# A change to a kernel

A Trainium2 kernel in Tile for eight cores. Each change is traced through the code before it is run; then its result is given, and at the end why.

## The reference

~~~python
import jax, jax.numpy as jnp
from jax import lax
import numpy as np
D_MODEL = 2048
BATCH = 1
SEQ = 256
DEPTH = 2
CHUNK = 64
N_MIXERS = 2
N_HEADS = 16
HEAD_DIM = D_MODEL // N_HEADS
Q_BLOCK = 128
SGU_CHUNK = 128
SGU_WIDTH = D_MODEL
SGU_GROUPS = 16
SGU_GROUP_DIM = SGU_WIDTH // SGU_GROUPS
D_FF = 4 * D_MODEL
N_FOX = (DEPTH + 1) // 2
N_SGU = DEPTH // 2
EPS = 1e-6
NEG_INF = -1e30
kernel_name = "fox_gmlp_interleaved_hybrid"
def rmsnorm(x, g):
    xf = x.astype(jnp.float32)
    y = xf * lax.rsqrt(jnp.mean(xf * xf, axis=-1, keepdims=True) + EPS)
    return (y * g.astype(jnp.float32)).astype(x.dtype)
def forgetting_attention(h, w_in, b_f, g_q, g_k, w_out):
    B, S, _ = h.shape
    proj = h @ w_in
    q, k, v, f_logit = jnp.split(proj, [D_MODEL, 2 * D_MODEL, 3 * D_MODEL], axis=-1)
    q = q.reshape(B, S, N_HEADS, HEAD_DIM)
    k = k.reshape(B, S, N_HEADS, HEAD_DIM)
    v = v.reshape(B, S, N_HEADS, HEAD_DIM)
    q = rmsnorm(q, g_q).astype(jnp.float32) * (HEAD_DIM ** -0.5)
    k = rmsnorm(k, g_k).astype(jnp.float32)
    log_f = jax.nn.log_sigmoid((f_logit + b_f).astype(jnp.float32))
    c = jnp.cumsum(log_f, axis=1).transpose(0, 2, 1)
    outs = []
    for i in range(S // Q_BLOCK):
        q0 = i * Q_BLOCK
        kend = q0 + Q_BLOCK
        qb = q[:, q0:kend]
        kb = k[:, :kend]
        vb = v[:, :kend]
        s = jnp.einsum('bqhd,bkhd->bhqk', qb, kb)
        s = s + (c[:, :, q0:kend, None] - c[:, :, None, :kend])
        q_pos = q0 + jnp.arange(Q_BLOCK)
        k_pos = jnp.arange(kend)
        mask = k_pos[None, :] <= q_pos[:, None]
        s = jnp.where(mask[None, None], s, NEG_INF)
        p = jax.nn.softmax(s, axis=-1)
        outs.append(jnp.einsum('bhqk,bkhd->bqhd', p.astype(vb.dtype), vb))
    o = jnp.concatenate(outs, axis=1).reshape(B, S, D_MODEL)
    return o @ w_out
def spatial_gating(h, w_in, b_in, g_v, w_s, b_s, w_out):
    B, S, _ = h.shape
    uv = jax.nn.gelu(h @ w_in + b_in)
    u, v = jnp.split(uv, 2, axis=-1)
    n_chunks = S // SGU_CHUNK
    v = v.reshape(B, n_chunks, SGU_CHUNK, SGU_GROUPS, SGU_GROUP_DIM)
    v = rmsnorm(v, g_v)
    tril = jnp.tril(jnp.ones((SGU_CHUNK, SGU_CHUNK), dtype=bool))
    w_causal = jnp.where(tril[None], w_s, jnp.zeros_like(w_s))
    mixed = jnp.einsum('gts,bnsgd->bntgd', w_causal, v)
    mixed = mixed + b_s.T[None, None, :, :, None]
    gated = u * mixed.reshape(B, S, SGU_WIDTH)
    return gated @ w_out
def squared_relu_mlp(h, w1, w2):
    a = jax.nn.relu(h @ w1)
    return (a * a) @ w2
def setup_float32(seed: int = 0) -> dict:
    key = jax.random.key(0)
    ks = jax.random.split(key, 20)
    f32 = jnp.float32
    d_in = D_MODEL ** -0.5
    x = jax.random.normal(ks[0], (BATCH, SEQ, D_MODEL), f32)
    g_mix = 1.0 + 0.05 * jax.random.normal(ks[1], (DEPTH, D_MODEL), f32)
    g_mlp = 1.0 + 0.05 * jax.random.normal(ks[2], (DEPTH, D_MODEL), f32)
    fox_w_in = d_in * jax.random.normal(ks[3], (N_FOX, D_MODEL, 3 * D_MODEL + N_HEADS), f32)
    fox_b_f = jnp.linspace(2.0, 6.0, N_HEADS, dtype=f32)[None, :] + 0.1 * jax.random.normal(ks[4], (N_FOX, N_HEADS), f32)
    fox_g_q = 1.0 + 0.05 * jax.random.normal(ks[5], (N_FOX, HEAD_DIM), f32)
    fox_g_k = 1.0 + 0.05 * jax.random.normal(ks[6], (N_FOX, HEAD_DIM), f32)
    fox_w_out = d_in * jax.random.normal(ks[7], (N_FOX, D_MODEL, D_MODEL), f32)
    sgu_w_in = d_in * jax.random.normal(ks[8], (N_SGU, D_MODEL, 2 * SGU_WIDTH), f32)
    sgu_b_in = 0.02 * jax.random.normal(ks[9], (N_SGU, 2 * SGU_WIDTH), f32)
    sgu_g_v = 1.0 + 0.05 * jax.random.normal(ks[10], (N_SGU, SGU_GROUPS, SGU_GROUP_DIM), f32)
    sgu_w_s = 0.5 * SGU_CHUNK ** -0.5 * jax.random.normal(ks[11], (N_SGU, SGU_GROUPS, SGU_CHUNK, SGU_CHUNK), f32)
    sgu_b_s = 1.0 + 0.1 * jax.random.normal(ks[12], (N_SGU, SGU_GROUPS, SGU_CHUNK), f32)
    sgu_w_out = SGU_WIDTH ** -0.5 * jax.random.normal(ks[13], (N_SGU, SGU_WIDTH, D_MODEL), f32)
    mlp_w1 = d_in * jax.random.normal(ks[14], (DEPTH, D_MODEL, D_FF), f32)
    mlp_w2 = 0.5 * D_FF ** -0.5 * jax.random.normal(ks[15], (DEPTH, D_FF, D_MODEL), f32)
    return {"x": x, "g_mix": g_mix, "g_mlp": g_mlp,
            "fox_w_in": fox_w_in, "fox_b_f": fox_b_f, "fox_g_q": fox_g_q, "fox_g_k": fox_g_k, "fox_w_out": fox_w_out,
            "sgu_w_in": sgu_w_in, "sgu_b_in": sgu_b_in, "sgu_g_v": sgu_g_v, "sgu_w_s": sgu_w_s, "sgu_b_s": sgu_b_s, "sgu_w_out": sgu_w_out,
            "mlp_w1": mlp_w1, "mlp_w2": mlp_w2}
def reference_float32(x, g_mix, g_mlp, fox_w_in, fox_b_f, fox_g_q, fox_g_k, fox_w_out,
              sgu_w_in, sgu_b_in, sgu_g_v, sgu_w_s, sgu_b_s, sgu_w_out, mlp_w1, mlp_w2):
    for i in range(DEPTH):
        h = rmsnorm(x, g_mix[i])
        j = i // N_MIXERS
        if i % N_MIXERS == 0:
            x = x + forgetting_attention(h, fox_w_in[j], fox_b_f[j], fox_g_q[j], fox_g_k[j], fox_w_out[j])
        else:
            x = x + spatial_gating(h, sgu_w_in[j], sgu_b_in[j], sgu_g_v[j], sgu_w_s[j], sgu_b_s[j], sgu_w_out[j])
        h = rmsnorm(x, g_mlp[i])
        x = x + squared_relu_mlp(h, mlp_w1[i], mlp_w2[i])
    return x
_drawn_inputs = setup_float32
def setup_float32(seed=0):
    import zlib
    import numpy as np
    out = dict(_drawn_inputs(seed))
    spreads = {}
    factors = {'fox_g_q': 3.941, 'fox_g_k': 4.481, 'sgu_b_in': 5.017, 'sgu_g_v': 6.966}
    for name, (base, spread) in spreads.items():
        noise = np.random.default_rng([zlib.crc32(name.encode()), seed]).standard_normal(out[name].shape)
        drawn = base * np.exp(spread * noise) if base else spread * noise
        out[name] = __import__('jax').numpy.asarray(drawn.astype(out[name].dtype))
    for name, factor in factors.items():
        out[name] = (out[name] * factor).astype(out[name].dtype)
    return out
def setup_inputs():
    return {k: jnp.asarray(v).astype(jnp.bfloat16) for k, v in setup_float32(0).items()}
def reference(**inputs):
    out = reference_float32(**{k: v.astype(jnp.float32) for k, v in inputs.items()})
    return jax.tree.map(lambda v: v.astype(jnp.bfloat16), out)
~~~

## The kernel

This version passes the check below.

~~~python
import concourse.bass as bass
from concourse import mybir
from concourse.masks import make_identity
BF = mybir.dt.bfloat16
F32 = mybir.dt.float32
AF = mybir.ActivationFunctionType
OP = mybir.AluOpType
AX = mybir.AxisListType
RG = [list(range(8))]
ALL = ("core_a", "core_b", "hbm")
P = 128
D = 2048
KT = 16
EPS = 1e-6
NEG = -1e30
DEPTH_DMA = 4
def input_shard_spec():
    return {
        "g_mlp": (None, ALL),
        "fox_b_f": (None, ALL),
        "fox_w_out": (None, None, ALL),
        "sgu_g_v": (None, ALL, None),
        "sgu_w_s": (None, ALL, None, None),
        "sgu_b_s": (None, ALL, None),
        "sgu_w_out": (None, None, ALL),
        "mlp_w1": (None, None, ALL),
        "mlp_w2": (None, ALL, None),
    }
def kernel(tc, ins, outs):
    nc = tc.nc
    with (
        tc.sbuf_pool(name="cst", bufs=1) as cst,
        tc.sbuf_pool(name="wts", bufs=3) as wts,
        tc.sbuf_pool(name="wk", bufs=2) as wk,
        tc.psum_pool(name="acc", bufs=3) as accp,
        tc.psum_pool(name="wm", bufs=1) as wmp,
        tc.psum_pool(name="sm", bufs=4) as smp,
    ):
        def cb(shape, dt, name):
            return cst.tile(shape, dt, name=name)
        ORDER = ["o", "xg1", "a2a0", "xg2", "g", "xg3", "a2a1", "fin"]
        NQ = 4
        QW = 256 // NQ
        rbuf = [[cb([P, 8, 256], BF, f"r{i}_{c}") for i in range(3)] for c in range(2)]
        recv = {("fw", 0): cb([P, 8, 2 * KT], BF, "fw")[:]}
        for i, n in enumerate(ORDER):
            for c in range(2):
                t = rbuf[c][i % 3]
                recv[n, c] = t[:]
                if c == 1 and n in ("a2a1", "fin"):
                    del recv[n, c]
                    tq = t[:].rearrange("p a b -> p (a b)").rearrange("p (q s f) -> p q s f", q=NQ, s=8)
                    for q in range(NQ):
                        recv[f"{n}q{q}", c] = tq[:, q]
                if n.startswith("xg"):
                    del recv[n, c]
                    th = t[:].rearrange("p a b -> p (a b)").rearrange("p (j s f) -> p j s f", j=2, s=8)
                    for j in range(2):
                        recv[f"{n}h{j}", c] = th[:, j]
                    recv["s" + n, c] = cb([P, 8, 2], BF, f"r_s{n}{c}")[:]
        dmas = []
        DEP = mybir.DependencyInfo(mybir.DependencyClass.Sync, mybir.DependencyReason.DATA)
        def chain(i, small=False):
            if len(dmas) >= DEPTH_DMA:
                tc.add_manual_dep(i.ins, dmas[-DEPTH_DMA].ins.name, DEP, reason="dma depth")
            if not small:
                dmas.append(i)
        x0 = ins["x"][0]
        rows0 = cb([KT, P], BF, "rows0")
        nc.scalar.dma_start(out=rows0[:], in_=ins["g_mix"][0].rearrange("(k p) -> k p", p=P))
        gqk_r = cb([1, 2, P], BF, "gqk_r")
        bf_b = cb([P, 2], BF, "bf_b")
        fwm = cb([P, 2, KT], BF, "fwm")
        xt = []
        for c in range(2):
            xt.append(wk.tile([P, D], BF, name=f"x{c}", tag="b4", bufs=5))
        def load_x(c):
            for h in range(2):
                chain(nc.sync.dma_start(out=xt[c][:, h * 1024:(h + 1) * 1024], in_=x0[c * P:(c + 1) * P, h * 1024:(h + 1) * 1024]))
        load_x(0)
        load_x(1)
        pid = nc.sync.partition_id()
        def group():
            t = wts.tile([P, 4, 4096], BF, name="w", tag="w")
            return t
        pending = []
        PUMP = {
            ("o", 0): 3, ("xg1", 0): 30, ("a2a0", 0): 3, ("xg2", 0): 10, ("g", 0): 4, ("xg3", 0): 1000,
        }
        def release(key, gate):
            pump(PUMP.get(key, 0), gate)
        def pump(n, gate=None):
            for _ in range(min(n, len(pending))):
                i = pending.pop(0)()
                if gate is not None:
                    tc.add_manual_dep(i.ins, gate.ins.name, DEP, reason="dma gate")
                gate = None
        def load_w(t, i, src, nsplit=4, extra=()):
            k, n = src.shape[1], src.shape[2]
            tv = t[:, i, :].rearrange("p (k n) -> p k n", k=k)
            st = k // nsplit
            def piece(j):
                d = nc.sync.dma_start(out=tv[:, j * st:(j + 1) * st, :], in_=src[:, j * st:(j + 1) * st, :])
                chain(d)
                if j < len(extra):
                    chain(nc.sync.dma_start(out=extra[j][0], in_=extra[j][1]), True)
                return d
            for j in range(nsplit):
                pending.append(lambda j=j: piece(j))
            return tv
        wqv = ins["fox_w_in"][0].rearrange("(k p) n -> p k n", p=P)
        g0 = group()
        NR = 8
        rows = cb([NR, P], BF, "rows")
        xs = cb([P, 2, 256], BF, "xs")
        extra = [
            [
                (fwm[:], ins["fox_w_in"][0, bass.ds(pid * 256, 256), 6144:6160].rearrange("(k p) n -> p k n", p=P)),
                (gqk_r[:, 0, :], ins["fox_g_q"][0].unsqueeze(0)),
                (gqk_r[:, 1, :], ins["fox_g_k"][0].unsqueeze(0)),
                (bf_b[:], ins["fox_b_f"][0].partition_broadcast(P)),
            ],
            [
                (rows[0:2, :], ins["g_mlp"][0].rearrange("(k p) -> k p", p=P)),
                (rows[2:4, :], ins["g_mix"][1, bass.ds(pid * 256, 256)].rearrange("(k p) -> k p", p=P)),
                (rows[4:6, :], ins["g_mlp"][1].rearrange("(k p) -> k p", p=P)),
            ],
            [(rows[6:8, :], ins["sgu_b_s"][0])],
        ]
        w_qkv = [load_w(g0, i, wqv[:, :, bass.ds(pid * 256 + 2048 * i, 256)], extra=extra[i]) for i in range(3)]
        pump(16)
        ident = cb([P, P], BF, "ident")
        make_identity(nc, ident[:])
        ones1 = cb([P, 1], BF, "ones1")
        nc.vector.memset(ones1[:], 1.0)
        tl = cb([P, 1], F32, "tl")
        nc.scalar.activation(tl[:], ones1[:], AF.Ln)
        euler = cb([P, 4], F32, "euler")
        nc.vector.memset(euler[:], 2.718281828459045)
        mhalf = cb([P, 4], F32, "mhalf")
        nc.vector.memset(mhalf[:], -0.5)
        ones = cb([P, P], BF, "ones")
        nc.vector.memset(ones[:], 1.0)
        ucum = cb([P, P], BF, "ucum")
        nc.gpsimd.affine_select(out=ucum[:], in_=ones[:], pattern=[[1, P]], compare_op=OP.is_ge, fill=0.0, base=0, channel_multiplier=-1)
        zer = cb([P, P], BF, "zer")
        nc.vector.memset(zer[:], 0.0)
        pidg = nc.gpsimd.partition_id()
        pidv = nc.vector.partition_id()
        mask = cb([P, P], BF, "mask")
        nc.gpsimd.affine_select(out=mask[:], in_=zer[:], pattern=[[-1, P]], compare_op=OP.is_ge, fill=NEG, base=0, channel_multiplier=1)
        rD = float(D) ** 0.5
        rH = float(P) ** 0.5
        wg_ps = wmp.tile([P, 3, P], F32, name="warm")
        warm_ps, gqk_ps = wg_ps[:, 0, :], wg_ps[:, 1:3, :]
        gt0 = cb([P, KT], F32, "gt0")
        gt = cb([P, NR], F32, "gt")
        gqk = cb([P, 2, P], F32, "gqk")
        def warm(n):
            for _ in range(n):
                nc.tensor.matmul(warm_ps, lhsT=ones[:], rhs=ones[:], start=True, stop=True)
        def setup_g0():
            t = smp.tile([P, KT], BF, name="sm_g0", tag="sm")
            nc.tensor.transpose(t[:], rows0[:], ident[0:KT, 0:KT])
            nc.vector.tensor_scalar(gt0[:], t[:], rD, None, OP.mult)
        def setup_gqk():
            nc.tensor.matmul(gqk_ps, lhsT=ones[0:1, :], rhs=gqk_r[:], start=True, stop=True)
            return gqk_ps
        def setup_gqk2(t):
            nc.vector.tensor_scalar(gqk[:, 0, :], t[:, 0, :], rH * float(P) ** -0.5, None, OP.mult)
            nc.vector.tensor_scalar(gqk[:, 1, :], t[:, 1, :], rH, None, OP.mult)
        def setup_gt():
            t = smp.tile([P, NR], BF, name="sm_gt", tag="sm")
            nc.tensor.transpose(t[:], rows[:], ident[0:NR, 0:NR])
            nc.vector.tensor_scalar(gt[:, 0:6], t[:, 0:6], rD, None, OP.mult)
            nc.vector.tensor_copy(gt[:, 6:8], t[:, 6:8])
        w_fo = load_w(g0, 3, ins["fox_w_out"][0].rearrange("(k p) n -> p k n", p=P))
        gv_b = cb([P, 2, P], BF, "gv_b")
        bin_b = cb([P, 2, 256], BF, "bin_b")
        ws = cb([P, 2, P], BF, "ws")
        sgu_consts = [
            (gv_b[:], ins["sgu_g_v"][0].partition_broadcast(P)),
            (bin_b[:], ins["sgu_b_in"][0].rearrange("(s n) -> s n", s=2)[:, bass.ds(pid * 256, 256)].partition_broadcast(P)),
            (ws[:], ins["sgu_w_s"][0].rearrange("g t s -> t g s")),
        ]
        def load_mlp(l):
            v1 = ins["mlp_w1"][l].rearrange("(k p) n -> p k n", p=P)
            v2 = ins["mlp_w2"][l].rearrange("(k p) n -> p k n", p=P)
            ga = group()
            a = [load_w(ga, t, v1[:, :, t * 256:(t + 1) * 256]) for t in range(4)]
            gb = group()
            b = [load_w(gb, t, v2[:, :, t * 512:(t + 1) * 512]) for t in range(4)]
            bv = gb[:].rearrange("p t (k d f) -> p t k d f", k=8, d=2)
            return a, b, bv
        gvb = cb([P, 2, P], F32, "gvb")
        wsT = cb([P, 2, P], BF, "wsT")
        def setup_sgu():
            nc.vector.tensor_scalar(gvb[:], gv_b[:], rH, None, OP.mult)
            wsT_ps = smp.tile([P, 2, P], BF, name="sm_ws", tag="sm")
            for g in range(2):
                nc.tensor.transpose(wsT_ps[:, g, :], ws[:, g, :], ident[:])
            nc.vector.tensor_copy(wsT[:], wsT_ps[:])
            for g in range(2):
                nc.gpsimd.affine_select(out=wsT[:, g, :], in_=wsT[:, g, :], pattern=[[1, P]], compare_op=OP.is_ge, fill=0.0, base=0, channel_multiplier=-1)
        w_mlp = [load_mlp(0), None]
        siv = ins["sgu_w_in"][0].rearrange("(k p) n -> p k n", p=P)
        gs = group()
        w_si = [None, None]
        for i, sl in enumerate((1, 0)):
            w_si[sl] = load_w(gs, i, siv[:, :, bass.ds(pid * 256 + 2048 * sl, 256)], extra=sgu_consts if i == 0 else ())
        w_so = load_w(gs, 2, ins["sgu_w_out"][0].rearrange("(k p) n -> p k n", p=P))
        w_mlp[1] = load_mlp(1)
        pump(6)
        all_recv = [t[:] for r in rbuf for t in r] + [t for k, t in recv.items() if k[0][0] == "s" or k[0] == "fw"]
        kT = cb([P, 2, 256], BF, "kT")
        v_all = cb([P, 2, 256], BF, "v_all")
        sp_all = cb([P, 2, 2, 2], BF, "sp_all")
        res = [None, None]
        with tc.collective(replica_groups=RG, shared_outs=all_recv, sems=len(recv)) as cc:
            sem = {k: cc.sems[i] for i, k in enumerate(recv)}
            def exchange(key, src):
                dst = recv[key]
                if key[0].startswith("a2a"):
                    n = cc.remote_dma_broadcast_einops(dst, src, remote_sem=sem[key], rearrange="R p S f -> S p R f")
                else:
                    n = cc.remote_dma_broadcast_einops(dst, src, remote_sem=sem[key], repeat="R p f -> S p R f")
                cc.wait_inc(sem[key], n, acquire=[dst])
                return dst
            def copy_xs(c):
                nc.gpsimd.tensor_copy(xs[:, c, :], xt[c][:, bass.ds(pidg * 256, 256)])
            def stage_res(c):
                t = smp.tile([P, 2, P], BF, name="sm_xr", tag="sm")
                for j in range(2):
                    nc.tensor.transpose(t[:, j, :], xs[:, c, j * P:(j + 1) * P], ident[:])
                hi = wk.tile([P, 2, P], BF, name=f"hi{c}")
                nc.scalar.copy(hi[:], t[:])
                res[c] = [hi]
            def mean_sq(ss, name):
                e = wk.tile([P, 1], F32, name="e" + name)
                nc.vector.tensor_scalar(e[:], ss, D * EPS, None, OP.add)
                return e
            def rsqrt(x, name, n=1):
                r = wk.tile([P, n], F32, name=name)
                nc.gpsimd.tensor_tensor(r[:], x, mhalf[:, 0:n], OP.pow)
                return r
            bulk = []
            busy = []
            R = {}
            def add(g):
                bulk.append(g)
                return g
            def fill(us, w=0.0):
                if busy:
                    return
                busy.append(1)
                while us > 0 and bulk:
                    t = next(bulk[0], None)
                    if t is None:
                        bulk.pop(0)
                    else:
                        us -= t
                busy.pop()
                warm(int(min(us, w) / 0.066))
            def until(g):
                while g in bulk:
                    fill(0.001)
            def run(g):
                for _ in g:
                    pass
            def stage_xs(c):
                ss2 = wk.tile([P, 2], F32, name="ss2")
                junk = wk.tile([P, 2, 1024], BF, name="junk", tag="b4", bufs=5)
                R["ss2", c] = ss2
                for h in range(2):
                    xh = xt[c][:, h * 1024:(h + 1) * 1024]
                    nc.scalar.activation(junk[:, h, :], xh, AF.Square, accum_out=ss2[:, h:h + 1])
            def stage_e(c):
                e = wk.tile([P, 1], F32, name="e0")
                nc.vector.scalar_tensor_tensor(e[:], R["ss2", c][:, 0:1], D * EPS, R["ss2", c][:, 1:2], OP.add, OP.add)
                R["e", c] = e
                R["rs", c] = rsqrt(e[:], "rs0")
                pe = wk.tile([P, 1], F32, name="pe")
                nc.vector.tensor_scalar(pe[:], e[:], P * EPS, None, OP.mult)
                R["pe", c] = pe
            def stage_x(c, nw=0):
                xgT = wk.tile([P, KT, P], BF, name="xgT", tag="b4", bufs=5)
                R["x", c] = xgT
                for b in range(4):
                    t = smp.tile([P, 4, P], BF, name="sm_xt", tag="sm")
                    for j in range(4):
                        k = b * 4 + j
                        nc.tensor.transpose(t[:, j, :], xt[c][:, k * P:(k + 1) * P], ident[:])
                    nc.vector.tensor_tensor(xgT[:, b * 4:b * 4 + 4, :], t[:], gt0[:, b * 4:b * 4 + 4].unsqueeze(2).to_broadcast([P, 4, P]), OP.mult)
                    warm(nw)
                    yield 0.27
            def mm_x(o, xgT, w, t=0.131, nw=0):
                for k in range(KT):
                    nc.tensor.matmul(o, lhsT=xgT[:, k, :], rhs=w[:, k, :], start=(k == 0), stop=(k == KT - 1))
                    if k % 4 == 3:
                        warm(nw)
                    if k < KT - 1:
                        yield t
            z = wk.tile([P, 2, 2], F32, name="z")
            def stage_z(c):
                ps = smp.tile([P, KT], F32, name="sm_z", tag="sm")
                run(mm_x(ps[:], R["x", c], R["fw"]))
                nc.vector.scalar_tensor_tensor(z[:, c, :], ps[:, bass.ds(pidv * 2, 2)], R["rs", c][:], bf_b[:], OP.mult, OP.add)
            def stage_gate_a():
                az = wk.tile([P, 2, 2], F32, name="az")
                nc.vector.scalar_tensor_tensor(az[:], z[:], -1.0, z[:], OP.mult, OP.min)
                mz = wk.tile([P, 2, 2], F32, name="mz")
                nc.vector.tensor_scalar(mz[:], z[:], -1.0, 0.0, OP.mult, OP.max)
                ez = wk.tile([P, 4], F32, name="ez")
                nc.gpsimd.tensor_tensor(ez[:], euler[:], az[:].rearrange("p a b -> p (a b)"), OP.pow)
                R["g"] = (mz, ez)
            def stage_gate_b():
                mz, ez = R["g"]
                lz = wk.tile([P, 2, 2], F32, name="lz")
                nc.scalar.activation(lz[:].rearrange("p a b -> p (a b)"), ez[:], AF.Ln, bias=1.0)
                R["g"] = (mz, lz)
            def stage_sp():
                mz, az = R["g"]
                sp = wk.tile([P, 2, 2], F32, name="sp")
                nc.vector.tensor_tensor(sp[:], mz[:], az[:], OP.add)
                nc.vector.tensor_copy(sp_all[:, :, :, 0], sp[:])
                nc.vector.tensor_tensor(sp_all[:, :, :, 1], sp[:], sp_all[:, :, :, 0], OP.subtract)
            def dummy_exp():
                dm = wk.tile([P, 1], F32, name="dm")
                nc.scalar.activation(dm[:], R["g"][1][:, 0, 0:1], AF.Exp, scale=-1.0)
            def stage_bias(c):
                s = accp.tile([P, 2, 256], F32, name="acc_s", tag="acc")
                for h in range(2):
                    nc.tensor.matmul(s[:, h, c * P:(c + 1) * P], lhsT=ident[:], rhs=mask[:], start=(h == 0), stop=False, skip_group_check=True)
                    for cs in range(c + 1):
                        for part in range(2):
                            l = sp_all[:, cs, h, part:part + 1].to_broadcast([P, P])
                            nc.tensor.matmul(s[:, h, cs * P:(cs + 1) * P], lhsT=l, rhs=ucum[:], start=False, stop=False, skip_group_check=True)
                            if cs < c:
                                nc.tensor.matmul(s[:, h, c * P:(c + 1) * P], lhsT=l, rhs=ones[:], start=False, stop=False, skip_group_check=True)
                return s
            def stage_q(c, i, nw=0):
                ps = accp.tile([P, 2, P], F32, name="acc_qk", tag="acc")
                R["qkp", c, i] = ps
                yield from mm_x(ps[:], R["x", c], w_qkv[i], nw=nw)
                yield 0.131
            def chain_sq(c, i):
                ps = R["qkp", c, i]
                sq = wk.tile([P, 2, P], F32, name="sq")
                s2 = wk.tile([P, 2], F32, name="s2")
                for h in range(2):
                    nc.scalar.activation(sq[:, h, :], ps[:, h, :], AF.Square, accum_out=s2[:, h:h + 1])
                R["s2", c, i] = s2
            def chain_pow(c, i):
                t2 = wk.tile([P, 2], F32, name="t2")
                nc.vector.tensor_scalar(t2[:], R["s2", c, i][:], R["pe", c][:], None, OP.add)
                R["sc2", c, i] = rsqrt(t2[:], "sc2", 2)
                zg = wk.tile([P, 2, P], F32, name="zg")
                nc.vector.tensor_tensor(zg[:], R["qkp", c, i][:], gqk[:, i:i + 1, :].to_broadcast([P, 2, P]), OP.mult)
                R["zg", c, i] = zg
            def chain_mul(c, i):
                qk = wk.tile([P, 2, P], BF, name=f"qk{i}")
                nc.vector.tensor_tensor(qk[:], R["zg", c, i][:], R["sc2", c, i][:].unsqueeze(2).to_broadcast([P, 2, P]), OP.mult)
                R["qk", c, i] = qk
            def stage_qT(c, i):
                qk = R["qk", c, i]
                tp = smp.tile([P, 2, P], BF, name="sm_qkT", tag="sm")
                for h in range(2):
                    nc.tensor.transpose(tp[:, h, :], qk[:, h, :], ident[:])
                if i == 0:
                    qT = wk.tile([P, 2, P], BF, name="qT")
                    nc.vector.tensor_copy(qT[:], tp[:])
                    return qT
                nc.vector.tensor_copy(kT[:, :, c * P:(c + 1) * P], tp[:])
            def stage_v(c, nw=0):
                ps = accp.tile([P, 256], F32, name="acc_v", tag="acc")
                yield from mm_x(ps[:], R["x", c], w_qkv[2], nw=nw)
                nc.scalar.activation(v_all[:, c, :], ps[:], AF.Copy, scale=R["rs", c][:])
                yield 0.131
            def attn_scores(c, qT, s):
                nk = (c + 1) * P
                for h in range(2):
                    nc.tensor.matmul(s[:, h, 0:nk], lhsT=qT[:, h, :], rhs=kT[:, h, 0:nk], start=False, stop=(h == 1), skip_group_check=True)
                nm = wk.tile([P, 2], F32, name="nm")
                nc.vector.tensor_reduce(nm[:], s[:, :, 0:nk], AX.X, OP.max, negate=True)
                p = wk.tile([P, 2, 256], BF, name="p")
                l = wk.tile([P, 2], F32, name="l")
                for h in range(2):
                    nc.scalar.activation(p[:, h, 0:nk], s[:, h, 0:nk], AF.Exp, bias=nm[:, h:h + 1], accum_out=l[:, h:h + 1])
                R["p", c] = (p, l)
            def attn_norm(c):
                p, l = R["p", c]
                nk = (c + 1) * P
                rl = wk.tile([P, 2], F32, name="rl")
                nc.vector.reciprocal(rl[:], l[:])
                for h in range(2):
                    nc.vector.tensor_scalar(p[:, h, 0:nk], p[:, h, 0:nk], rl[:, h:h + 1], None, OP.mult)
                R["p", c] = p
            def attn_pT(c, dve=False):
                p = R["p", c]
                pt = smp.tile([P, 2, 2, P], BF, name="sm_pT", tag="sm")
                for h in range(2):
                    for b in range(c + 1):
                        nc.tensor.transpose(pt[:, h, b, :], p[:, h, b * P:(b + 1) * P], ident[:])
                pT = wk.tile([P, 2, 2, P], BF, name="pT")
                i = (nc.vector.tensor_copy if dve else nc.scalar.copy)(pT[:, :, 0:c + 1, :], pt[:, :, 0:c + 1, :])
                R["pT", c] = pT
                return i
            def attn_o(c):
                pT = R["pT", c]
                o = smp.tile([P, 2, P], F32, name="sm_o", tag="sm")
                for h in range(2):
                    for b in range(c + 1):
                        i = nc.tensor.matmul(o[:, h, :], lhsT=v_all[:, b, h * P:(h + 1) * P], rhs=pT[:, h, b, :], start=(b == 0), stop=(b == c))
                release(("o", c), i)
                oT = wk.tile([P, 256], BF, name="oT")
                nc.scalar.copy(oT[:], o[:].rearrange("p a b -> p (a b)"))
                r = exchange(("o", c), oT[:])
                if c == 1:
                    gl = wk.tile([P, 1], F32, name="gl")
                    nc.scalar.activation(gl[:], oT[:, 0:1], AF.Gelu_apprx_tanh)
                return r
            def open_res(c, j, name):
                ps = smp.tile([P, P], F32, name=name, tag="sm")
                for i, part in enumerate(res[c]):
                    nc.tensor.matmul(ps[:], lhsT=ident[:], rhs=part[:, j, :], start=(i == 0), stop=False)
                return ps
            def post_half(c, j, ps, gcol, key):
                pay = wk.tile([P, P], BF, name=f"pay{j}")
                nc.vector.tensor_scalar(pay[:], ps[:], gt[:, gcol + j:gcol + j + 1], None, OP.mult)
                r = exchange((f"{key}h{j}", c), pay[:])
                if j == 0:
                    R["sqx", c] = wk.tile([P, 2, P], BF, name="sqx")
                nc.scalar.activation(R["sqx", c][:, j, :], ps[:], AF.Square)
                return r
            def post(c, ps, r, key, f):
                sqx = R["sqx", c]
                f()
                st = smp.tile([P, 1], F32, name="sm_st", tag="sm")
                for j in range(2):
                    nc.tensor.matmul(st[:], lhsT=sqx[:, j, :], rhs=ones1[:], start=(j == 0), stop=(j == 1))
                sth = wk.tile([P, 2], BF, name="sth")
                nc.vector.tensor_copy(sth[:, 0:1], st[:])
                nc.vector.tensor_tensor(sth[:, 1:2], st[:], sth[:, 0:1], OP.subtract)
                rst = exchange(("s" + key, c), sth[:])
                hi = wk.tile([P, 2, P], BF, name=f"hi{c}")
                lo = wk.tile([P, 2, P], BF, name=f"lo{c}")
                for j in range(2):
                    nc.scalar.copy(hi[:, j, :], ps[j][:])
                    nc.vector.tensor_tensor(lo[:, j, :], ps[j][:], hi[:, j, :], OP.subtract)
                res[c] = [hi, lo]
                R[key, c] = (r, rst)
            def gathered_ss(r, name):
                ss = wk.tile([P, 1], F32, name=name)
                nc.vector.tensor_reduce(ss[:], r, AX.XY, OP.add)
                return ss
            def xk(r, k):
                if type(r) is list:
                    return r[k % 2][:, k // 2, :]
                return r[:, k // 2, (k % 2) * P:(k % 2) * P + P]
            HALVES = [list(range(0, KT, 2)), list(range(1, KT, 2))]
            def stage_proj(c, r, w, gcol, key, f):
                pss, rr = [], []
                for j in range(2):
                    ps = open_res(c, j, "sm_pr")
                    for k in range(KT):
                        i = nc.tensor.matmul(ps[:], lhsT=w[:, k, j * P:(j + 1) * P], rhs=xk(r, k), start=False, stop=(k == KT - 1))
                    pss.append(ps)
                    rr.append(post_half(c, j, ps, gcol, key))
                release((key, c), i)
                post(c, pss, rr, key, f)
            def mlp1(c, l, key, ts=range(4)):
                w1 = w_mlp[l][0]
                r = R[key, c][0]
                if 0 in ts:
                    R["a", c] = wk.tile([P, 8, P], BF, name="aT")
                aT = R["a", c]
                for t in ts:
                    ps = accp.tile([P, 2, P], F32, name="acc_h", tag="acc")
                    if t == 0:
                        order = [(j, k) for hk in HALVES for j in range(2) for k in hk]
                    else:
                        order = [(j, k) for j in range(2) for k in range(KT)]
                    for n, (j, k) in enumerate(order):
                        nc.tensor.matmul(ps[:, j, :], lhsT=w1[t][:, k, j * P:(j + 1) * P], rhs=xk(r, k), start=(n == 0), stop=(n == 2 * KT - 1), skip_group_check=True)
                        if n < 2 * KT - 1:
                            yield 0.066
                    rl = wk.tile([P, 2, P], F32, name="relu")
                    nc.scalar.activation(rl[:], ps[:], AF.Relu)
                    nc.vector.tensor_tensor(aT[:, 2 * t:2 * t + 2, :], rl[:], rl[:], OP.mult)
                    yield 0.066
            def mlp2(c, l, key):
                w2 = w_mlp[l][1]
                aT = R["a", c]
                part = wk.tile([P, 8, 256], BF, name="part", tag="b4", bufs=5)
                rsq = wk.tile([P, 1], F32, name="rsq")
                for t in range(4):
                    for u in range(2 if t == 3 else 1):
                        n = 256 if t == 3 else 512
                        ps = accp.tile([P, n], F32, name="acc_y", tag="acc")
                        for h in range(8):
                            i = nc.tensor.matmul(ps[:], lhsT=aT[:, h, :], rhs=w2[t][:, h, u * n:(u + 1) * n], start=(h == 0), stop=(h == 7))
                            if u == 1 and h == 7:
                                release(("a2a%d" % l, c), i)
                            if h < 7:
                                yield 0.263 * n / 512
                        if t == 0:
                            ss = gathered_ss(R[key, c][1], "ssm")
                            e = mean_sq(ss[:], "em")
                            nc.vector.reciprocal(rsq[:], e[:])
                        o = part[:, 2 * t + u:2 * t + u + n // 256, :].rearrange("p a b -> p (a b)")
                        if t < 3 or u == 1:
                            nc.scalar.activation(o, ps[:], AF.Copy, scale=rsq[:])
                        else:
                            nc.vector.tensor_scalar(o, ps[:], rsq[:], None, OP.mult)
                        if u == 1:
                            R["p", c] = exchange(("a2a%d" % l, c), part[:])
                        yield 0.263 * n / 512
            def mlp2_q(c, l, key, q):
                w2 = w_mlp[l][2]
                aT = R["a", c]
                if q == 0:
                    rsq = wk.tile([P, 1], F32, name="rsq")
                    ss = gathered_ss(R[key, c][1], "ssm")
                    e = mean_sq(ss[:], "em")
                    nc.vector.reciprocal(rsq[:], e[:])
                    R["rsq", c] = rsq
                    R["part", c] = wk.tile([P, NQ, 8, QW], BF, name="part", tag="b4", bufs=5)
                rsq = R["rsq", c]
                part = R["part", c]
                last = q == NQ - 1
                nt = 2 if last else 4
                for u in range(4 // nt):
                    ps = accp.tile([P, nt * 2 * QW], F32, name="acc_y", tag="acc")
                    for h in range(8):
                        nc.tensor.matmul(ps[:], lhsT=aT[:, h, :], rhs=w2[:, u * nt:(u + 1) * nt, h, :, q * QW:(q + 1) * QW], start=(h == 0), stop=(h == 7))
                        if h < 7:
                            yield 0.263 * nt / 4
                    o = part[:, q, u * nt * 2:(u + 1) * nt * 2, :].rearrange("p a b -> p (a b)")
                    if u == 1 or q % 2 == 0:
                        nc.scalar.activation(o, ps[:], AF.Copy, scale=rsq[:])
                    else:
                        nc.vector.tensor_scalar(o, ps[:], rsq[:], None, OP.mult)
                    if u == 4 // nt - 1:
                        R["p", c, q] = exchange((f"a2a{l}q{q}", c), part[:, q])
                    yield 0.263 * nt / 4
            def final_q(c, q):
                r = R["p", c, q]
                ps = smp.tile([P, QW], F32, name="sm_f", tag="sm")
                j, o = divmod(q * QW, P)
                for n, part in enumerate(res[c]):
                    nc.tensor.matmul(ps[:], lhsT=part[:, j, :], rhs=ident[:, o:o + QW], start=(n == 0), stop=False)
                for s in range(8):
                    nc.tensor.matmul(ps[:], lhsT=ident[:], rhs=r[:, s, :], start=False, stop=(s == 7))
                o = wk.tile([P, QW], BF, name="ofq")
                if q % 2:
                    nc.scalar.copy(o[:], ps[:])
                else:
                    nc.vector.tensor_copy(o[:], ps[:])
                f = exchange((f"finq{q}", c), o[:])
                nc.sync.dma_start(out=outs[0][0, c * P:(c + 1) * P, :].rearrange("p (a b) -> p a b", a=8)[:, :, q * QW:(q + 1) * QW], in_=f)
            def stage_red(c, gcol, key, f):
                r = R["p", c]
                pss, rr = [], []
                if c == 1:
                    x = slice(P, 2 * P)
                    sm = wk.tile([P, P], F32, name="fsumh")
                    shi = wk.tile([P, P], BF, name="shi")
                    slo = wk.tile([P, P], BF, name="slo")
                    nc.vector.tensor_reduce(sm[:], r.rearrange("p s f -> p f s")[:, x, :], AX.X, OP.add)
                    nc.vector.tensor_copy(shi[:], sm[:])
                    nc.vector.tensor_tensor(slo[:], sm[:], shi[:], OP.subtract)
                for j in range(2):
                    x = slice(j * P, (j + 1) * P)
                    if j == c == 1:
                        fill(1.0)
                    ps = open_res(c, j, "sm_rd")
                    terms = [shi[:], slo[:]] if j == c == 1 else [r[:, q, x] for q in range(8)]
                    for n, t in enumerate(terms):
                        i = nc.tensor.matmul(ps[:], lhsT=t, rhs=ident[:], start=False, stop=(n == len(terms) - 1))
                    pss.append(ps)
                    rr.append(post_half(c, j, ps, gcol, key))
                release((key, c), i)
                post(c, pss, rr, key, f)
            def sgu_in(c):
                r, rst = R["xg2", c]
                ss = gathered_ss(rst, "sss")
                rs = rsqrt(mean_sq(ss[:], "es")[:], "rss")
                h = wk.tile([P, 2, 256], F32, name="h")
                uv = wk.tile([P, 2, 256], F32, name="uv")
                R["uv", c] = uv
                for i in (1, 0):
                    ps = accp.tile([P, 256], F32, name="acc_uv", tag="acc")
                    for n, k in enumerate(HALVES[0] + HALVES[1]):
                        nc.tensor.matmul(ps[:], lhsT=xk(r, k), rhs=w_si[i][:, k, :], start=(n == 0), stop=(n == KT - 1))
                        if n < KT - 1:
                            yield 0.131
                    nc.vector.scalar_tensor_tensor(h[:, i, :], ps[:], rs[:], bin_b[:, i, :], OP.mult, OP.add)
                    nc.scalar.activation(uv[:, i, :], h[:, i, :], AF.Gelu_apprx_tanh)
                    if i == 1:
                        sv = wk.tile([P, 2], F32, name="sv")
                        vs = wk.tile([P, 2, P], F32, name="vs")
                        for g in range(2):
                            vg = uv[:, 1, g * P:(g + 1) * P]
                            nc.vector.scalar_tensor_tensor(vs[:, g, :], vg, 1.0, vg, OP.mult, OP.mult, accum_out=sv[:, g:g + 1])
                        tv = wk.tile([P, 2], F32, name="tv")
                        nc.vector.tensor_scalar(tv[:], sv[:], P * EPS, None, OP.add)
                        rv = rsqrt(tv[:], "rv", 2)
                    else:
                        vn = wk.tile([P, 2, P], BF, name="vn")
                        R["vn", c] = vn
                        for g in range(2):
                            nc.vector.scalar_tensor_tensor(vn[:, g, :], uv[:, 1, g * P:(g + 1) * P], rv[:, g:g + 1], gvb[:, g, :], OP.mult, OP.mult)
                    yield 0.131
            def sgu_mix(c):
                vn, uv = R["vn", c], R["uv", c]
                mx = smp.tile([P, 2, P], F32, name="sm_mx", tag="sm")
                gated = wk.tile([P, 2, P], BF, name="gated")
                R["gated", c] = gated
                for g in range(2):
                    nc.tensor.matmul(mx[:, g, :], lhsT=wsT[:, g, :], rhs=vn[:, g, :], start=True, stop=True)
                for g in range(2):
                    nc.vector.scalar_tensor_tensor(gated[:, g, :], mx[:, g, :], gt[:, 6 + g:7 + g], uv[:, 0, g * P:(g + 1) * P], OP.add, OP.mult)
            def sgu_out(c):
                gated = R["gated", c]
                tp = smp.tile([P, 2, P], BF, name="sm_gT", tag="sm")
                for g in range(2):
                    i = nc.tensor.transpose(tp[:, g, :], gated[:, g, :], ident[:])
                release(("g", c), i)
                gT = wk.tile([P, 256], BF, name="gT")
                nc.vector.tensor_copy(gT[:], tp[:].rearrange("p a b -> p (a b)"))
                R["g", c] = exchange(("g", c), gT[:])
            def stage_final(c):
                r = R["p", c]
                sm = wk.tile([P, 256], F32, name="fsum")
                nc.vector.tensor_reduce(sm[:], r.rearrange("p s f -> p f s"), AX.X, OP.add)
                ps = smp.tile([P, 256], F32, name="sm_f", tag="sm")
                for j in range(2):
                    for n, part in enumerate(res[c]):
                        nc.tensor.matmul(ps[:, j * P:(j + 1) * P], lhsT=part[:, j, :], rhs=ident[:], start=(j == 0 and n == 0), stop=(j == 1 and n == 1), skip_group_check=True)
                o = wk.tile([P, 256], BF, name="of")
                nc.vector.tensor_tensor(o[:], ps[:], sm[:], OP.add)
                f = exchange(("fin", c), o[:])
                nc.sync.dma_start(out=outs[0][0, c * P:(c + 1) * P, :].rearrange("p (a b) -> p a b", a=8), in_=f)
            def f(us, w=0.0):
                return lambda: fill(us, w)
            with tc.manual_schedule(engines={mybir.EngineType.PE, mybir.EngineType.Activation, mybir.EngineType.DVE, mybir.EngineType.Pool, mybir.EngineType.SP}):
                fwa = exchange(("fw", 0), fwm[:].rearrange("p a b -> p (a b)"))
                R["fw"] = fwa.rearrange("p r (a b) -> p (r a) b", b=KT)
                warm(22)
                stage_xs(0)
                stage_xs(1)
                setup_g0()
                run(stage_x(0))
                def step(g, n):
                    for _ in range(n):
                        next(g, None)
                qa = stage_q(0, 0)
                xb = stage_x(1)
                stage_e(0)
                step(xb, 1)
                warm(6)
                step(qa, 4)
                step(xb, 1)
                warm(2)
                step(qa, 4)
                step(xb, 1)
                warm(2)
                step(qa, 4)
                stage_e(1)
                step(xb, 2)
                setup_gqk2(setup_gqk())
                step(qa, 5)
                chain_sq(0, 0)
                stage_z(0)
                chain_pow(0, 0)
                stage_z(1)
                stage_gate_a()
                chain_mul(0, 0)
                stage_gate_b()
                qb = stage_q(1, 0)
                ka = stage_q(0, 1)
                step(ka, 17)
                stage_sp()
                qTa = stage_qT(0, 0)
                chain_sq(0, 1)
                chain_pow(0, 1)
                dummy_exp()
                sa = stage_bias(0)
                add(qb)
                fill(1.2)
                chain_mul(0, 1)
                stage_qT(0, 1)
                va = stage_v(0)
                bulk.insert(0, va)
                fill(0.4)
                attn_scores(0, qTa, sa)
                until(va)
                attn_norm(0)
                copy_xs(0)
                copy_xs(1)
                attn_pT(0, True)
                fill(0.4)
                oa = attn_o(0)
                until(qb)
                chain_sq(1, 0)
                chain_pow(1, 0)
                chain_mul(1, 0)
                setup_gt()
                kb = add(stage_q(1, 1))
                stage_res(0)
                until(kb)
                chain_sq(1, 1)
                chain_pow(1, 1)
                vb = stage_v(1)
                def b_out():
                    chain_mul(1, 1)
                    qTb = stage_qT(1, 0)
                    sb = stage_bias(1)
                    stage_qT(1, 1)
                    add(vb)
                    fill(0.4)
                    attn_scores(1, qTb, sb)
                    attn_norm(1)
                    until(vb)
                    stage_res(1)
                stage_proj(0, oa, w_fo, 0, "xg1", b_out)
                ma = add(mlp1(0, 0, "xg1", (0, 1)))
                fill(1.0)
                attn_pT(1)
                fill(0.6)
                ob = attn_o(1)
                until(ma)
                run(mlp1(0, 0, "xg1", (2,)))
                add(mlp1(0, 0, "xg1", (3,)))
                stage_proj(1, ob, w_fo, 0, "xg1", f(1.0))
                add(mlp1(1, 0, "xg1", (0, 1)))
                m0a = add(mlp2(0, 0, "xg1"))
                until(m0a)
                def middle(c, l, d=0.0):
                    fill(2.8 if c == 0 else 4.5)
                    if c == 0:
                        setup_sgu()
                    stage_red(c, 2, "xg2", f(1.0))
                    fill(1.0 + d)
                    run(sgu_in(c))
                    fill(1.4)
                    sgu_mix(c)
                    fill(0.9)
                    sgu_out(c)
                    fill(2.8 + d)
                    stage_proj(c, R["g", c], w_so, 4, "xg3", f(1.0))
                    fill(1.0)
                add(mlp1(1, 0, "xg1", (2, 3)))
                m0b = add(mlp2(1, 0, "xg1"))
                middle(0, 0)
                until(m0b)
                add(mlp1(0, 1, "xg3"))
                m1a = add(mlp2(0, 1, "xg3"))
                middle(1, 0, 0.3)
                until(m1a)
                add(mlp1(1, 1, "xg3"))
                for q in range(NQ):
                    add(mlp2_q(1, 1, "xg3", q))
                fill(4.4)
                stage_final(0)
                while len(bulk) > NQ - 1:
                    until(bulk[0])
                for q in range(NQ):
                    fill(2.1)
                    final_q(1, q)
~~~

## The check

Each version is built for the chip and then run in the instruction-level simulator with its race detector on. The run must end, and the outputs must be finite and agree with the reference within bounds. A version can fail by a data race, a semaphore race, a deadlock, NaN or inf, wrong values, a read of memory that it has not written, or a refusal by the build. The simulator fills memory that was never written with NaN and refuses most reads of bytes that still belong to an earlier tile. Tile gives a tile its slot at its first write; tiles of one tag take their slots in the order in which the code first writes them, while other ready work may be reordered; a deadlock over slots is found when the kernel is built.

## Change 1, to the kernel above

~~~diff
--- before.py
+++ after.py
@@ -85,7 +85,8 @@
             return t
         pending = []
         PUMP = {
-            ("o", 0): 3, ("xg1", 0): 30, ("a2a0", 0): 3, ("xg2", 0): 10, ("g", 0): 4, ("xg3", 0): 1000,
+            ("o", 0): 3, ("xg1", 0): 13, ("xg1", 1): 17, ("a2a0", 0): 3, ("xg2", 0): 1, ("sxg2", 0): 9, ("g", 0): 4, ("xg3", 0): 2,
+            ("a2a0", 1): 3, ("xg2", 1): 1, ("sxg2", 1): 9, ("g", 1): 4, ("xg3", 1): 1000,
         }
         def release(key, gate):
             pump(PUMP.get(key, 0), gate)
@@ -426,7 +427,10 @@
                 return ps
             def post_half(c, j, ps, gcol, key):
                 pay = wk.tile([P, P], BF, name=f"pay{j}")
-                nc.vector.tensor_scalar(pay[:], ps[:], gt[:, gcol + j:gcol + j + 1], None, OP.mult)
+                if j == 0 and c == 1 and key == "xg2":
+                    nc.scalar.activation(pay[:], ps[:], AF.Copy, scale=gt[:, gcol + j:gcol + j + 1])
+                else:
+                    nc.vector.tensor_scalar(pay[:], ps[:], gt[:, gcol + j:gcol + j + 1], None, OP.mult)
                 r = exchange((f"{key}h{j}", c), pay[:])
                 if j == 0:
                     R["sqx", c] = wk.tile([P, 2, P], BF, name="sqx")
@@ -440,7 +444,8 @@
                     nc.tensor.matmul(st[:], lhsT=sqx[:, j, :], rhs=ones1[:], start=(j == 0), stop=(j == 1))
                 sth = wk.tile([P, 2], BF, name="sth")
                 nc.vector.tensor_copy(sth[:, 0:1], st[:])
-                nc.vector.tensor_tensor(sth[:, 1:2], st[:], sth[:, 0:1], OP.subtract)
+                i = nc.vector.tensor_tensor(sth[:, 1:2], st[:], sth[:, 0:1], OP.subtract)
+                release(("s" + key, c), i)
                 rst = exchange(("s" + key, c), sth[:])
                 hi = wk.tile([P, 2, P], BF, name=f"hi{c}")
                 lo = wk.tile([P, 2, P], BF, name=f"lo{c}")
@@ -572,7 +577,7 @@
                 for j in range(2):
                     x = slice(j * P, (j + 1) * P)
                     if j == c == 1:
-                        fill(1.0)
+                        fill(1.4)
                     ps = open_res(c, j, "sm_rd")
                     terms = [shi[:], slo[:]] if j == c == 1 else [r[:, q, x] for q in range(8)]
                     for n, t in enumerate(terms):
@@ -736,29 +741,29 @@
                 add(mlp1(1, 0, "xg1", (0, 1)))
                 m0a = add(mlp2(0, 0, "xg1"))
                 until(m0a)
-                def middle(c, l, d=0.0):
-                    fill(2.8 if c == 0 else 4.5)
+                def middle(c, l, us):
+                    fill(us[0])
                     if c == 0:
                         setup_sgu()
-                    stage_red(c, 2, "xg2", f(1.0))
-                    fill(1.0 + d)
+                    stage_red(c, 2, "xg2", f(us[1]))
+                    fill(us[2])
                     run(sgu_in(c))
-                    fill(1.4)
+                    fill(us[3])
                     sgu_mix(c)
-                    fill(0.9)
+                    fill(us[4])
                     sgu_out(c)
-                    fill(2.8 + d)
-                    stage_proj(c, R["g", c], w_so, 4, "xg3", f(1.0))
-                    fill(1.0)
+                    fill(us[5])
+                    stage_proj(c, R["g", c], w_so, 4, "xg3", f(us[6]))
+                    fill(us[7])
                 add(mlp1(1, 0, "xg1", (2, 3)))
                 m0b = add(mlp2(1, 0, "xg1"))
-                middle(0, 0)
+                middle(0, 0, (2.8, 1.0, 1.0, 1.4, 0.9, 2.8, 1.0, 1.0))
                 until(m0b)
                 add(mlp1(0, 1, "xg3"))
                 m1a = add(mlp2(0, 1, "xg3"))
-                middle(1, 0, 0.3)
-                until(m1a)
-                add(mlp1(1, 1, "xg3"))
+                middle(1, 0, (2.9, 0.8, 1.9, 2.0, 1.1, 3.2, 1.0, 1.0))
+                bulk.insert(0, mlp1(1, 1, "xg3", (0, 1)))
+                add(mlp1(1, 1, "xg3", (2, 3)))
                 for q in range(NQ):
                     add(mlp2_q(1, 1, "xg3", q))
                 fill(4.4)
~~~

### Trace

1. The diff, hunk by hunk.
- `PUMP`: splits the weight-load releases over more keys. It touches the points at which pieces of the tag "w" tiles (3 slots) are issued on SP.
- `post_half`: for j=0, c=1, key "xg2", `pay` is written by ScalarE from PSUM instead of VectorE.
- `post`: names the `tensor_tensor` and calls `release(("s" + key, c), i)`.
- `stage_red`: `fill(1.0)` becomes `fill(1.4)`.
- `middle`: takes a tuple of fill times.
- Tail: `until(m1a)` is removed. `mlp1(1, 1, "xg3", (0, 1))` is inserted at the front of `bulk`, and `(2, 3)` is added behind `m1a`.

2. Pump counts. After `pump(16)` drains the 12 qkv pieces, pending gets 4 (w_fo) + 32 (MLP 0) + 12 (gs) + 32 (MLP 1) = 80. `pump(6)` leaves 74: 14 of ga0, 16 of gb0, 12 of gs, 16 of ga1, 16 of gb1. ("o",0) takes 3, so 11 of ga0 remain. ("xg1",0) takes 13: those 11 and 2 of gb0. ("xg1",1) takes 17: 14 of gb0 and 3 of gs. ("a2a0",0) brings gs to 6, ("xg2",0) to 7, and ("sxg2",0) to 12 with 4 of ga1. ("g",0) makes ga1 8, ("xg3",0) 10, ("a2a0",1) 13, ("xg2",1) 14. ("sxg2",1) gives ga1 16 and gb1 7, ("g",1) gb1 11, and ("xg3",1) the rest.

3. Is every layer-0 weight written before its first read in the code? `mlp1(0, 0, ...)` is created after `stage_proj(0, ...)`, where all of ga0 is out. `mlp2(0, 0, "xg1")` is added after `stage_proj(1, ...)`, where gb0 is complete. The `sgu_consts` ride on the first three gs pieces, also out at ("xg1",1), ahead of `setup_sgu()`. `sgu_in(0)` runs after `stage_red` has returned, by which time all 12 gs pieces are out. This closes.

4. Do slots admit a cycle? gs reuses g0's slot; its first piece now follows the last `w_fo` matmul of `stage_proj(1)`. ga1's first four pieces are issued on SP at ("sxg2",0), while `mlp1(1, 0, "xg1", (2, 3))` still reads ga0. All gs pieces precede them on SP, so the ga0 reads on PE need nothing from behind that wait. gb1 starts after `until(m0b)`, so gb0's reads are already issued. The new gate is a VectorE instruction that depends on the stats matmuls, not on the gated loads. No cycle is seen.

5. Is ga1 written before `mlp1(0, 1, "xg3")` reads it in the fills of `middle(1, ...)`? Each `next` issues one matmul costing 0.066, with 32 per t. `fill(2.9)` issues 44, `fill(1.4)` 22 (66 in all), and `fill(0.8)` 13 (79). Those are t=0, t=1 and part of t=2, needing 12 pieces; at least 13 are out from the start. ("sxg2",1) then completes all 16 before t=3 begins at matmul 96. This closes.

6. Is gb1 written in time for `m1a`? `fill(1.9)` issues 29 (108). `fill(2.0)` issues the last 20 of mlp1 (1.32) and 3 of mlp2 at 0.263. `fill(1.1)` issues 5, making 8: exactly t=0, whose 4 pieces are among the 7 out. `sgu_out(1)` releases ("g",1), so 11 pieces are out. `fill(3.2)` issues 13, making 21, ending at t=2, h=4. That h lies in piece index 10, the eleventh. It closes with no later piece needed before ("xg3",1).

7. The ScalarE write of `pay`: `nc.scalar.activation(pay[:], ps[:], AF.Copy, scale=gt[:, ...])` reads PSUM and writes an SBUF bf16 tile. The Trainium skill's ScalarE page allows a per-partition pointer scale and PSUM operands. The scale column is fp32 [P, 1] of `gt`, written by `setup_gt()` long before. The following exchange reads `pay` through Tile's dependency. This closes.

8. How far is `m1a` at the end of `middle(1, ...)`? After 21 matmuls the `f(1.0)` in `post` issues 3 at 0.263 (0.789) and, with t=3 split into two u halves at 0.1315 each, 2 more: 26. `fill(1.0)` issues 8: 34. The generator has 24 + 16 = 40 matmuls, so 6 remain, all in u=1. The exchange that sets `R["p", c]` comes only after the last of them.

9. What happens to those 6? `bulk.insert(0, mlp1(1, 1, "xg3", (0, 1)))` places 64 steps of 0.066 = 4.224 ahead. `fill(4.4)` consumes them all and has 0.176 left, which issues 2 steps of 0.1315. `m1a` stands at 36 of 40. The old `until(m1a)` that guaranteed completion is gone, and the next call is `stage_final(0)`.

10. `stage_final(0)` begins `r = R["p", c]`. The only assignments of `R["p", 0]` so far are attention's, overwritten by `mlp2(0, 0, ...)`: `R["p", c] = exchange(("a2a%d" % l, c), part[:])` with l=0. So `r` is `recv["a2a0", 0]`, not `recv["a2a1", 0]`. In `ORDER`, "a2a0" has index 2, so it is `rbuf[0][2]`; "xg3" has index 5, also `rbuf[0][2]`. The bytes now hold the gathered, gain-scaled "xg3" halves of chunk 0, with features on partitions. `nc.vector.tensor_reduce(sm[:], r.rearrange("p s f -> p f s"), ...)` sums eight such blocks in place of the eight MLP partials, and that sum is added to the residual and sent as the output for rows 0 to 127.

11. Would this show first as a race or an unwritten read? Both xg3 halves fill the whole of `rbuf[0][2]`, each acquired by `cc.wait_inc(sem[key], n, acquire=[dst])`, and nothing for chunk 0 rewrites that tile afterwards. The "fin" exchange lands in `rbuf[0][1]`, last read as "g" in `stage_proj(0)`. Each core sends its second xg3 half only after those reads, and the fin payload depends on xg3 data from all cores. So the early fin is ordered. The data are finite.

12. Does the interleaving hang? With tag "acc" at 3 slots, `m1a`'s half-done u=1 accumulator holds one, the inserted mlp1's t=0 a second, and its t=1 can take u=0's, whose evacuation is already issued. `aT` for chunk 1 replaces the slot read by the finished `m0b`, not chunk 0's. `m1a` itself finishes later in `while len(bulk) > NQ - 1`, and its "a2a1" exchange completes with no reader. Chunk 1 uses `R["p", 1, q]` and stays correct.

13. Weighing: the pump schedule, the slots and the new ScalarE operand all hold. The certain fault is in the tail, fixed when the code is traced and independent of hardware timing: 4 matmuls of `m1a` are still outstanding, so the final reduction for chunk 0 takes the old view. The forecast is a run that ends with finite but badly wrong values in the first 128 rows.

Verdict before the run: it gives wrong values (chance of passing: 4 in 100).

### Result

The version gave wrong values.

~~~text
AssertionError: relative error 8.767633e+01 > 2e-2
assert 87.67632816238921 < 0.02
~~~

## Trying a fix

Steps 8 to 10 found this fault: the relative error 8.767633e+01 against 2e-2 is `stage_final(0)` reducing the "a2a0" view. Every step of `m1a` must be traced before `r = R["p", c]`; `until(m1a)` behind `fill(4.4)` supplies that and keeps the inserted `mlp1` first.

~~~diff
--- before.py
+++ after.py
@@ -768,4 +768,5 @@
                     add(mlp2_q(1, 1, "xg3", q))
                 fill(4.4)
+                until(m1a)
                 stage_final(0)
                 while len(bulk) > NQ - 1:
~~~

`until(m1a)` issues the matmuls left in u=1, the evacuation and the "a2a1" exchange, so `R["p", 0]` names the right view. The inserted t=0 and t=1 need two accumulators beside the open one, which three slots allow. `mlp1(1, 1, "xg3", (2, 3))` and the four `mlp2_q` still drain in the `while` loop before `final_q`. What remains is a race or slot fault in the order that the added line gives; steps 2 to 7 make that unlikely. Chance of passing: 90 in 100.

The patched version passed the check.

The pass confirms that the stale view was the failure, and the doubts about slots, races and order did not come true in the check; the patched version was not run on a chip. The patch cures the fault: `until(m1a)` traces the four outstanding steps. It keeps the inserted `mlp1` first and gives up only an early `stage_final(0)`, which was never correct. No run tested the `PUMP` or ScalarE hunks alone. No other place needs mending: `final_q` looks up `R["p", c, q]`, a key without an older view. One sentence before the run was wrong: the `while` loop stops at `NQ - 1`, that is three generators, so it drains `mlp1(1, 1, "xg3", (2, 3))` and the first `mlp2_q` only. The other three are traced by the `fill(2.1)` calls between the `final_q` calls.

## Why change 1 failed

A view looked up under `R["p", c]` is whatever the last traced `exchange` stored there, so the generator that stores the new one has to be drained before the lookup. In the passing kernel `until(m1a)` after `middle(1, ...)` did that; a fill budget does it only where the remaining steps fit in it. The read is ordered by the "xg3" counts announced with `acquire=[dst]`, so no race shows. On a chip the same wrong operand would be read, by the code (not run).

The trace in hindsight. The forecast was right, and steps 8 to 10 decided it. Recounting gives the same 44, 66, 79 and 108 for `mlp1`, then 3, 8, 21, 26, 34 and 36 of 40 for `m1a`. The pump totals of step 2 also recount, as does step 6's match of h=4 with the eleventh piece. The pass of the patched version bears out that the pump order, the slots and the ScalarE operand, doubted or cleared in steps 2 to 7 and 12, hold in the check beside the one added line.

To carry over. When a change removes or reorders a drain of traced generators, count the remaining steps against the fill budget up to the next consumer. Check also whether its lookup key, here `R["p", c]`, already holds an older view that would be used silently.
